# A change to a kernel

A Trainium2 kernel in raw Bass. Each change is traced through the code before it is run; then its result is given, and at the end why.

## The inputs

From the reference program:

~~~python
D_MODEL = 1024
BATCH = 1
SEQ = 256
DEPTH = 2
D_MIX = D_MODEL
N_GROUPS = 4
GROUP_WIDTH = D_MIX // N_GROUPS
HEAD_DIM = 64
N_HEADS_GROUP = GROUP_WIDTH // HEAD_DIM
CONF_KERNEL = 31
SHORT_KERNEL = 3
FFN_KERNEL = 3
D_FF = 2816
BLOCK_Q = 128
RET_CHUNK = 128
ROPE_BASE = 10000.0
NORM_EPS = 1e-6
N_IN_SLICES = 12
D_IN = N_IN_SLICES * GROUP_WIDTH
DEPTH_2 = 1
GRID_W = 64
CTX_LEN = 256
NH_M = 4
DQK_M = D_MODEL // 8
DV_M = D_MODEL // 4
MLSTM_CHUNK = 128
NH_D = 8
DH_D = D_MODEL // 16
Q_BLOCK = 128
N_EXPERTS = 32
TOP_K = 4
D_FF_2 = D_MODEL
SWIGLU_LIMIT = 7.0
SWIGLU_ALPHA = 1.702
EXPERT_BLOCK = 128
SPLIT_SIZES = (NH_M * DQK_M, NH_M * DQK_M, NH_M * DV_M, 4 * NH_M, NH_M * DV_M,
               NH_D * 2 * DH_D, NH_D * 2 * DH_D, NH_D * 2 * DH_D, D_MODEL, D_MODEL)
IN_COLS = sum(SPLIT_SIZES)
_drawn_inputs = setup_inputs
def setup_inputs(seed=0):
    out = dict(first_inputs(seed))
    for name, value in second_inputs(seed + 1).items():
        if name != "x":
            out[name + "_2"] = value
    return out
def setup_inputs(seed=0):
    import zlib
    import numpy as np
    out = dict(_drawn_inputs(seed))
    spreads = {}
    factors = {'conf_ln_b': 4.476,
     'ctx_2': 2.887,
     'ada_b_2': 4.112,
     'norm1_g_2': 8.0,
     'norm2_g_2': 6.953,
     'mlstm_gate_b_2': 2.72,
     'mlstm_norm_g_2': 8.0,
     'diff_lambda_2': 8.0,
     'diff_norm_g_2': 8.0,
     'router_b_2': 8.0,
     'exp_b1_2': 28.921,
     'exp_b2_2': 64.0,
     'final_norm_g_2': 8.979}
    for name, (base, spread) in spreads.items():
        noise = np.random.default_rng([zlib.crc32(name.encode()), seed]).standard_normal(out[name].shape)
        drawn = base * np.exp(spread * noise) if base else spread * noise
        out[name] = jnp.asarray(drawn.astype(out[name].dtype))
    for name, factor in factors.items():
        out[name] = (out[name] * factor).astype(out[name].dtype)
    return out
~~~

## The kernel

This version passes the check below. Parts that the changes do not touch are left out, as marked.

~~~python
from contextlib import ExitStack
import numpy as np
import concourse.bass as bass
from concourse import mybir
F32 = mybir.dt.float32
F32R = mybir.dt.float32r
ALU = mybir.AluOpType
ACT = mybir.ActivationFunctionType
AX = mybir.AxisListType.X
P = 128
T = 256
TT = T // P
D = 1024
KC = D // P
DEPTH = 2
GW = 256
HD = 64
NH = GW // HD
CONF_K = 31
SC_K = 3
# ... lines 21 to 27 left out
CAT_AT = XHAT_AT + 2 * 2048
HALF = 2048
TILE_ORDER = ((0, 0), (1, 0), (0, 1), (1, 1), (2, 0), (2, 1), (3, 0), (3, 1))
ROW_SLICES = (4, 5, 6, 7, 8)
# ... lines 32 to 71 left out
        decay.append(np.concatenate([diag, full, diag], axis=1) * SCALE)
# ... lines 73 to 112 left out
NHM, DQK, DV = 4, 128, 256
ST = 2 * TT
S = ST * P
NHD, DHD = 8, 64
N_EXP, TOP_K = 32, 4
CAP = 64
PAIRS = N_EXP // 2
# ... lines 120 to 130 left out
def shape_constants2():
# ... lines 132 to 142 left out
    first = (d % (2 * nf)) < nf
# ... lines 144 to 185 left out
B2_BANKS = [("CT", i, i) for i in range(4)] + [("XT", i, 4 + i) for i in range(4)]
# ... lines 187 to 202 left out
for _h in range(NHD):
# ... lines 204 to 207 left out
    B2_BANKS += [("O", _h, 5)]
for _g in (0, 1):
    B2_BANKS += ([("pa", 2, 4)] if _g else []) + [("pa", 2 * _g + 1, 7), ("pb", 2 * _g, 6), ("pb", 2 * _g + 1, 5)]
    B2_BANKS += [("BT", i, i) for i in range(4)] if _g == 0 else []
# ... lines 212 to 221 stand in the diff
PACKED_KINDS = [slot for slot in B2_SLOTS if slot[0] not in ("wa", "wb", "wo")]
def bank_rounds(items):
    used, where = [0] * 8, {}
    for kind, i, b in items:
# ... lines 226 to 232 left out
    if key in MOE_WHERE:
        b, n = MOE_WHERE[key]
        return b, l * MOE_FILLS[b] + (DEPTH * LAYER_FILLS[b] + B2_FILLS[b] + n)
    if key in B2_WHERE:
# ... lines 237 to 240 left out
def build_program(nc, w, out):
    with ExitStack() as ctx:
        def sb(name, n, p=P):
            return ctx.enter_context(nc.sbuf_tensor(name, [p, n], F32))
        def sem(name):
            return ctx.enter_context(nc.semaphore(name))
        psum = ctx.enter_context(nc.psum_tensor("psum", [P, 8, 512], F32))
# ... lines 248 to 271 left out
        ident, ones, suffix = cst("ident"), cst("ones"), cst("suffix")
# ... lines 273 to 387 left out
        b1_rows, b1_split = (f(CAT_AT + 2048, 2 * D) for f in (at, split_at))
# ... lines 389 to 394 left out
        xgT = at(mid, KC * P, KC, P)
        pick = at(mid + 1024, TT * P, TT, P)
        pick_gated = at(mid + 1280, TT * P, TT, P)
        spread_T = at(mid + 1536, T)
# ... lines 399 to 401 left out
        actT = at(low, KC * P, KC, P)
        pick_e = split_at(low + 1024, P)
        gT = at(low + 1152, T)
        out_sb = at(CAT_AT, D)
        routed_at = [SPARE]
        def routed(n, *shape):
            a = routed_at[0]
            routed_at[0] += n
            assert routed_at[0] <= SPARE + 1536
            return shaped(const[:, a:a + n], shape)
        n_wide = N_EXP + 4
        logits, others, exps = (routed(TT * n_wide, TT, n_wide) for _ in range(3))
# ... lines 414 to 420 stand in the diff
        small = sb("small", 672)
        small_at = [0]
        def tiny(n, *shape):
            a = small_at[0]
# ... lines 425 to 427 left out
        modT = tiny(64, 32, 2)
        scale1, shift1 = tiny(16, 2, KC), tiny(16, 2, KC)
        scale2 = tiny(KC)
# ... lines 431 to 447 left out
        evacuated = [sem(f"bank{b}_evacuated") for b in range(8)]
# ... lines 449 to 464 left out
        rq_ready, rk_ready, ret_var_ready, ret_std_ready, ret_ready = (
            sem(n) for n in ("rq_ready", "rk_ready", "ret_var_ready", "ret_std_ready", "ret_ready"))
        conf_ready, conf_sq_ready, conf_normed, conf_cat = (
            sem(n) for n in ("conf_conv_ready", "conf_sq_ready", "conf_normed", "conf_cat_ready"))
        sc_cat = sem("sc_cat_ready")
        tap_ready, silu_ready, ff_ready = (sem(n) for n in ("first_tap_ready", "silu_ready", "ff_ready"))
        out_stored = sem("out_stored")
# ... lines 472 to 475 left out
        (early_loaded, ctx_loaded, g_bias_loaded, norm_row_loaded, late_loaded, siluc_ready, scale1_ready, ctx_hat_ready,
         gate_abs_ready, gate_log_ready, gate_ready, cummax_ready, m_neg_ready, decay_exp_ready,
         h_ready, h_normed, lam_sum_ready, lam_exp_ready, qk_ready, row_max_ready, probs_ready,
         attn_ready, b_normed, y_ready) = (sem(n) for n in names)
        pairs_step, mask_ready, exp_ready, gates_ready, passes_ready = (
            sem(n) for n in ("pairs_step", "chosen_ready", "exp_ready", "expert_gates_ready", "passes_ready"))
        picks_ready, sig_ready, hidden_ready, combined, out_ready = (
            sem(n) for n in ("picks_ready", "glu_sigmoid_ready", "hidden_ready", "pair_combined", "out_ready"))
        expert_slot_free, b1_loaded, b2_loaded = sem("expert_slot_free"), sem("b1_rows_loaded"), sem("b2_rows_loaded")
        out_high_ready, out_split_ready = sem("w_out_high_ready"), sem("w_out_split_ready")
        cat_high_ready, cat_split_ready = sem("cat_high_ready"), sem("cat_split_ready")
        third_part_loaded = sem("third_slot_part_loaded")
# ... lines 488 to 496 stand in the diff
            b = i % 2 if i >= 16 else 0
            n = i + 1 if i < 16 else 16 * (b == 0) + (i - 16) // 2 + 1
            return cond_chunks[b], cond_loaded[b], 16 * n
        def bank_of(key):
            return earlier_fills(key, 0)[0]
        def fill(pe, key, l):
            b, n = earlier_fills(key, l)
            pe.wait_ge(evacuated[b], n + 1)
            return psum[:, b, :]
        def take(eng, key, l):
            b, n = earlier_fills(key, l)
            eng.wait_ge(filled[b], n + 1)
            return psum[:, b, :]
        def after_evacuation(eng, key, l):
            b, n = earlier_fills(key, l)
            eng.wait_ge(evacuated[b], n + 2)
# ... lines 513 to 515 left out
        def half_ready(eng, h, l):
            eng.wait_ge(half_loaded[h % RING], 16 * (l * LAYER_ROUNDS + (h // RING + 1)))
# ... lines 518 to 527 left out
        def unit_weights(n, v):
            slot, j = UNITS[n]
            kind, g = LAYER_SLOTS[slot]
            rows = kind == "in" and 2 * g + j // 2 in ROW_SLICES
            n_k = 1 if kind == "down" else 4 if rows else KC
# ... lines 533 to 612 left out
        def place_of(n, odd):
            return (n + 2 * odd) % PAIR_RING
        def expert_place(n, odd):
            s_ = place_of(n, odd)
            if s_ == 1:
# ... lines 618 to 629 stand in the diff
                pair(j + 1, j + 1, 0)
# ... lines 631 to 640 stand in the diff
        def load_mixer_rows(eng, l):
            eng.dma_start(mix_row[:, 0:D], w["norm_mix_post"][l:l + 1, :].partition_broadcast(P)).then_inc(mix_rows_loaded, 16)
            eng.dma_start(mix_row[:, D:], w["ret_norm_g"][l:l + 1, :].partition_broadcast(P)).then_inc(mix_rows_loaded, 16)
        def load_ffn_parameters(eng, l):
            eng.dma_start(cols[:, COL_FFN_PRE:N_COLS], w["cols"][l][:, COL_FFN_PRE:N_COLS]).then_inc(ffn_par_loaded, 16)
            eng.dma_start(ffn_row, w["norm_ffn_post"][l:l + 1, :].partition_broadcast(P)).then_inc(ffn_par_loaded, 16)
# ... lines 647 to 650 left out
        def _(sp):
# ... lines 652 to 676 left out
            def load_cond():
                i = n_cond[0]
                n_cond[0] += 1
                to, loaded, _ = cond_place(i)
# ... lines 681 to 688 left out
            for l in range(DEPTH):
                for n in range(len(LAYER_SLOTS)):
                    load_slot(l, n)
                    if l == 0 and n == 1:
# ... lines 693 to 695 left out
                        sp.dma_start(cond_work[:, 0:2 * D], w["c_rows"].partition_broadcast(P)).then_inc(c_loaded, 16)
# ... lines 697 to 709 left out
            def pair(it, j, odd, part=None):
                for n, (kind, q) in enumerate(PAIR_SLOTS):
                    src = w["exp_w1_2" if kind == "w1" else "exp_w2_2"][j, q]
                    to = expert_place(n, odd)
                    loaded = expert_loaded[place_of(n, odd)]
                    if part == "first" and n == 2:
                        sp.wait_ge(w_split, DEPTH * len(UNITS) + len(B2_UNITS) - 4)
                        sp.dma_start(to[:, 0:2 * HALF], src[:, 0:2 * HALF]).then_inc(third_part_loaded, 16)
                        sp.wait_ge(w_split, DEPTH * len(UNITS) + len(B2_UNITS))
# ... lines 719 to 738 stand in the diff
            for i in range(4):
                t, half = divmod(i, 2)
                cut = slice(512 * half, 512 * half + 512)
                sp.wait_ge(out_ready, i + 1)
                sp.dma_start(out[t * P:(t + 1) * P, cut], xhat[:, t, cut]).then_inc(out_stored, 16)
            sp.wait_ge(out_stored, 64)
        @block.gpsimd
        def _(pool):
# ... lines 747 to 750 left out
            for dst, src in ((flatten(gate_w), w["gate_w_2"]),
# ... lines 752 to 756 left out
                pool.dma_start(dst, src).then_inc(early_loaded, 16)
            pool.dma_start(ctx_row, w["ctx_2"].rearrange("b (t p) d -> p (b t) d", p=P)).then_inc(ctx_loaded, 16)
            for i, c0 in enumerate((2 * D, 5 * D)):
                pool.dma_start(g_rows[:, i, :], w["ada_b_2"][:, c0:c0 + D].partition_broadcast(P)).then_inc(g_bias_loaded, 16)
# ... lines 761 to 775 left out
        def _(act):
# ... lines 777 to 781 left out
            def flat(v):
                return v.rearrange("p a b -> p (a b)")
# ... lines 784 to 810 left out
            def evac(key, l, out_, in_, func=ACT.Copy, **kw):
                nc.scalar.activation(out_, in_, func, **kw).then_inc(evacuated[bank_of(key)], 1)
# ... lines 813 to 953 left out
            def second():
# ... lines 955 to 1094 left out
                                             scale=1.0 / D)
                evac(("R", 3), l, flat(xT[:, 6:8, :]), take(act, ("R", 3), l))
                evac(("LP", 0), l, logit_parts, take(act, ("LP", 0), l)[:, 0:T])
                act.wait_ge(mask_ready, 1)
# ... lines 1099 to 1121 stand in the diff
                        act.wait_ge(combined, 3 * PAIRS * n + (1 + t if half else 0))
                        i = 2 * t + half
                        step(nc.scalar.activation(xhat[:, t, 512 * half:512 * half + 512], psum[:, i, :], ACT.Square,
                                                  accum_out=half_sumsq[:, i:i + 1]), l)
# ... lines 1126 to 1136 left out
        def _(dve):
            n_step = [0]
            def step(ins, l, wait=True):
                n_step[0] += 1
                ins.then_inc(dve_step, 1)
                if wait:
# ... lines 1143 to 1191 left out
            def conditioning(i, v):
                chunk, loaded, n = cond_place(i)
# ... lines 1194 to 1220 left out
            def layer(l):
# ... lines 1222 to 1236 left out
                def conf_taps(lo, hi):
                    for k in range(lo, hi):
                        for c in (0, 1):
                            wk = cols[:, COL_CONF_W + 2 * k + c:COL_CONF_W + 2 * k + c + 1]
                            src = conf_pad[:, c, k:k + T]
# ... lines 1242 to 1298 left out
                for k in range(SC_K):
                    for c in (0, 1):
                        wk = cols[:, COL_SC_W + 2 * k + c:COL_SC_W + 2 * k + c + 1]
                        src = sc_pad[:, c, k:k + T]
                        if k == 0:
                            step(nc.vector.tensor_scalar(sc_c[:, c, :], src, wk, None, ALU.mult), l, wait=False)
                        else:
                            dve.wait_ge(dve_step, n_step[0] - 1)
                            step(nc.vector.scalar_tensor_tensor(out=sc_c[:, c, :], in0=src, scalar=wk,
                                                                in1=sc_c[:, c, :], op0=ALU.mult, op1=ALU.add),
                                 l, wait=k == SC_K - 1 and c == 1)
# ... lines 1310 to 1396 left out
            def second():
# ... lines 1398 to 1720 left out
                for t in range(TT):
                    ins = nc.vector.scalar_tensor_tensor(out=by_pair(pair_slot)[:, t], in0=pairs(b[:, t * N_EXP:(t + 1) * N_EXP]),
                                                         scalar=1.0, in1=pairs(chosen[:, t, :]), op0=ALU.add, op1=ALU.mult)
                    if t == 0:
                        step(ins, l, wait=False)
                ins.then_inc(evacuated[bank_of(("PC", 0))], 1)
                after_evacuation(dve, ("PC", 0), l)
                step(nc.vector.tensor_scalar(pair_slot, pair_slot, -1.0, None, ALU.add), l)
                def expert_gates():
                    dve.wait_ge(exp_ready, 1)
                    step(nc.vector.tensor_tensor(gate_row, exps[:, :, 0:N_EXP], chosen, ALU.mult), l)
                    step(nc.vector.tensor_reduce(gate_sum, gate_row, AX, ALU.add), l)
                    step(nc.vector.reciprocal(gate_inv, gate_sum), l)
                    nc.vector.tensor_tensor(gate_row, gate_row, gate_inv.unsqueeze(2).broadcast_to([P, TT, N_EXP]), ALU.mult
                                            ).then_inc(gates_ready, 1)
                    dve.wait_ge(gates_ready, 1)
                    for t in range(TT):
                        step(nc.vector.tensor_copy(by_pair(pair_gate)[:, t], pairs(gate_row[:, t, :])), l, wait=t == 1)
                def count_passes():
                    b = take(dve, ("CN", 0), l)
                    nc.vector.tensor_reduce(most, b[:, 0:N_EXP], AX, ALU.max).then_inc(evacuated[bank_of(("CN", 0))], 1)
                    after_evacuation(dve, ("CN", 0), l)
                    step(nc.vector.tensor_scalar(n_pass, most, float(CAP), 1.0, ALU.is_gt, ALU.add), l)
                    for k in range(2, T // CAP):
                        step(nc.vector.scalar_tensor_tensor(out=n_pass, in0=most, scalar=float(k * CAP), in1=n_pass,
# ... lines 1746 to 1751 stand in the diff
                        n_pair_step[0] += 1
# ... lines 1753 to 1774 stand in the diff
                        nc.vector.tensor_tensor(b2_rows[0:N_EXP, :], b2_rows[0:N_EXP, :], g_rows[0:N_EXP, 1, :], ALU.mult
                                                ).then_inc(b2_scaled, 1)
                        low_ = slice(N_EXP, 2 * N_EXP)
                        dve.wait_ge(b1_high_ready, 1)
                        nc.vector.tensor_tensor(b1_split[low_, :], b1_rows[low_, :], b1_high[low_, :], ALU.subtract
                                                ).then_inc(b1_split_ready, 1)
                    for n in (0, 1):
                        nc.vector.tensor_scalar(glu[n], take(dve, ("GLU", n), it), LIMIT, None, ALU.min
                                                ).then_inc(evacuated[bank_of(("GLU", n))], 1)
                        nc.vector.tensor_scalar(lin[n], take(dve, ("LIN", n), it), LIMIT, -LIMIT, ALU.min, ALU.max
                                                ).then_inc(evacuated[bank_of(("LIN", n))], 1)
                        after_evacuation(dve, ("LIN", n), it)
                        pair_step(nc.vector.scalar_tensor_tensor(out=lin[n], in0=lin[n], scalar=1.0, in1=glu[n],
                                                                 op0=ALU.add, op1=ALU.mult))
                        dve.wait_ge(sig_ready, 2 * it + (n + 1))
# ... lines 1790 to 1801 stand in the diff
                    for half in (0, 1):
                        cut = slice(512 * half, 512 * half + 512)
                        nc.vector.scalar_tensor_tensor(out=xhat[:, t, cut], in0=psum[:, 2 * t + half, :],
                                                       scalar=rinv[:, t:t + 1], in1=final_row[:, cut],
# ... lines 1806 to 1811 left out
        def _(pe):
            def mm(out_, lhsT, rhs, first=True, last=True):
                return nc.tensor.matmul(out_, lhsT, rhs, start=first, stop=last)
            def done(ins, key):
                ins.then_inc(filled[bank_of(key)], 1)
# ... lines 1817 to 1820 left out
            def transposed(key0, l, n, rows=xhat, wait=True):
# ... lines 1822 to 1834 left out
            def turn(key, l, t):
# ... lines 1836 to 1848 left out
            def diagonal_scores(key, l, keysT, queries, c):
                rows = [slice(HD * m, HD * m + HD) for m in (0, 1)]
# ... lines 1851 to 1855 left out
            def tokens_down(key, l, n, lhs, ks, first, last, free, banks=range(4)):
                wt = slot_ready(pe, n, l, 4)
# ... lines 1858 to 1866 left out
            def second():
# ... lines 1868 to 1884 left out
                def column_units_by_rows(b, kind, s):
                    units = []
                    for k in range(KC):
                        if k % 2 == 0:
                            pe.wait_ge(u_ready, k // 2 + 1)
                        for c in (0, 1):
                            if k == 0:
                                units.append(next_unit(kind, s, c))
                            for i, (a, v) in enumerate(PASSES):
                                ins = nc.tensor.matmul(b[:, c * T:(c + 1) * T], units[c][a][:, k, :], u_split[v][:, k, T:],
                                                       start=k + c + i == 0, stop=k == KC - 1 and i == 2,
                                                       skip_group_check=True)
# ... lines 1897 to 1942 left out
                def token_rows(key, s, tiles, second=None, within_first=None):
                    skip_slot(key, s)
                    for j in range(4):
# ... lines 1946 to 1948 left out
                        order = list(enumerate(tiles))
                        if j == 0 and within_first:
                            order = order[2:] + order[:2]
# ... lines 1952 to 2068 left out
                for h in range(NHD):
                    pe.wait_ge(qk_ready, h + 1)
                    for i in range(4):
                        t, m = divmod(i, 2)
                        b = fill(pe, ("S", 4 * h + i), l)
                        rows = slice(DHD * m, DHD * m + DHD)
# ... lines 2075 to 2154 left out
                pe.sem_inc(combined, 2)
                def start_sum(i):
                    t, n = divmod(i, 2)
                    fill(pe, ("YM", i), l)
                    sum_up(i, ident, x[:, t, 512 * n:512 * n + 512], True)
# ... lines 2160 to 2162 left out
                for kk in (0, 1):
                    for i in (2 * kk, 2 * kk + 1):
                        after_evacuation(pe, ("R", i), l)
                    for q in range(4):
# ... lines 2167 to 2172 stand in the diff
                for t in range(TT):
                    ins = mm(b[:, t * N_EXP:(t + 1) * N_EXP], logit_parts[:, t * P:(t + 1) * P], cst2("pick"))
                done(ins, ("L", 0))
                start_sum(2)
# ... lines 2177 to 2179 left out
                before = cst2("before")
                mm(b[:, 0:N_EXP], before, chosen[:, 0, :])
                mm(b[:, N_EXP:2 * N_EXP], ones, chosen[:, 0, :], True, False)
                done(mm(b[:, N_EXP:2 * N_EXP], before, chosen[:, 1, :], False, True), ("PC", 0))
# ... lines 2184 to 2206 stand in the diff
                            k = 4 * g + c
# ... lines 2208 to 2278 stand in the diff
                                              wt[xx](k, 512 * n, 512 * n + 512), q + k == 0, q + k == 4)
                                if xx and q and k == 3:
# ... lines 2281 to 2293 stand in the diff
                        if rows_of and k % 2 == 0:
                            after_evacuation(pe, (rows_of, k // 2), l)
                            after_evacuation(pe, (rows_of, 4 + k // 2), l)
                        for i, (a, v) in enumerate(PASSES):
                            ins = mm(b, wu[a][:, k, :], hT_split[:, v, k, :], k + i == 0, k == KC - 1 and i == 2)
                    return ins
                def project(s):
                    for i in (2 * s, 2 * s + 1):
                        b = fill(pe, ("s", i), l)
                        for j in (0, 1):
# ... lines 2304 to 2308 left out
                            else:
                                for c in (0, 1):
                                    for k in range(4):
                                        for q, (a, v) in enumerate(PASSES):
                                            ins = nc.tensor.matmul(
                                                b[:, c * T:(c + 1) * T], hT_split[:, v, 4 * j + k, c * P:(c + 1) * P],
                                                wu[a][:, k, :], start=j + c + k + q == 0, stop=j == 1 and k == 3 and q == 2,
                                                skip_group_check=True)
# ... lines 2317 to 2359 left out
                for c in (0, 1):
                    b = fill(pe, ("SB", c), l)
                    for h in (2 * c, 2 * c + 1):
                        pe.wait_ge(sb_attn, NH * l + h + 1)
                        rows = slice((h % 2) * HD, (h % 2 + 1) * HD)
# ... lines 2365 to 2410 left out
                for n in range(MIX_UNITS, len(UNITS) - 2):
# ... lines 2412 to 2415 left out
                    last = item_of_layer_unit(n) is not None
# ... lines 2417 to 2462 left out
    return np.ascontiguousarray(np.concatenate([chunks(inputs[n]) for n in names], axis=2))
def pack_cols2(inputs):
    ada = np.asarray(inputs["ada_b_2"])[0].reshape(6, D)[[0, 1, 3, 4]].reshape(-1)
    flat = np.concatenate([np.asarray(inputs["norm1_g_2"])[0], np.asarray(inputs["norm2_g_2"])[0], ada])
# ... lines 2467 to 2471 left out
def pack_columns(a, width):
# ... lines 2473 to 2475 left out
    n = len(lead)
    return np.ascontiguousarray(a.transpose(*range(n), n + 2, n + 1, n, n + 3)).reshape(*lead, -1, P, KC * width)
def pack_rows(a, n_k):
    a = np.asarray(a)
# ... lines 2480 to 2488 stand in the diff
def pack_weights(inputs):
    up = pack_columns(np.asarray(inputs["ffn_up"]), 256).reshape(DEPTH, 2, FFC // 2, P, HALF)
    w_in2 = np.asarray(inputs["w_in_2"])[0]
    by_slot = []
# ... lines 2493 to 2497 left out
    gates = w_in2[:, W_IN2_COLS["gates"]:W_IN2_COLS["gates"] + 16]
    return dict(
        w_in=pack_columns(inputs["w_in"], 256), ffn_up=np.ascontiguousarray(up.transpose(0, 2, 1, 3, 4)),
        w_out=pack_rows(inputs["w_out"], 2), ffn_down=pack_rows(inputs["ffn_down"], 2),
# ... lines 2502 to 2509 stand in the diff
    import concourse.bacc as bacc
    from concourse.bass_utils import run_bass_kernel_spmd
    nc = bacc.Bacc("TRN2", target_bir_lowering=False, num_devices=1, dynamic_dma_scratch_size=4096)
    arrays = {n: np.ascontiguousarray(a) for n, a in inputs.items() if n not in PACKED}
# ... lines 2514 to 2521 left out
~~~

## The check

Each version is built for the chip and then run in the instruction-level simulator with its race detector on. The run must end, and the outputs must be finite and agree with the reference within bounds. A version can fail by a data race, a semaphore race, a deadlock, NaN or inf, wrong values, a read of memory that it has not written, or a refusal by the build. The simulator fills memory that was never written with NaN and refuses most reads of bytes that still belong to an earlier tile. The race detector takes semaphore waits and drains, with what follows from them, as order. Queue order serves between TensorE's matmuls and transposes, except in the row-tile case below; on another engine it does not order a compute instruction's write after an earlier compute instruction's read, whatever the distance. It also counts as data races, when nothing orders them, two engines on one PSUM bank and 32-partition quadrant, reads included; two matmuls from different row tiles of one tiling mode into one bank and quadrant; and two Pool instructions in which different Q7 cores both read or both write the same 16 partitions, the cores being counted from each operand's start partition. A wait on an engine's compute instruction covers its earlier compute instructions. Most reads of SBUF or PSUM bytes last written under another tensor's name are refused, padding included.

## Change 1, to the kernel above

~~~diff
--- before.py
+++ after.py
@@ -212,10 +212,10 @@
     B2_BANKS += [("wa", 2 * _g, 0), ("wa", 2 * _g + 1, 1), ("wb", 2 * _g, 2), ("wb", 2 * _g + 1, 3)]
 B2_BANKS += [("LB", 0, 0)] + [("wo", i, 4 + i) for i in range(4)]
 B2_BANKS += [("R", i, i) for i in range(4)]
-B2_BANKS += [("LP", 0, 4), ("L", 0, 5), ("PC", 0, 6), ("CN", 0, 7), ("gT", 0, 0)]
+B2_BANKS += [("LP", 0, 4), ("L", 0, 5), ("PC", 0, 6), ("CN", 0, 7)]
 B2_BANKS += [("YM", i, i) for i in range(4)]
 MOE_BANKS = [("G", 0, 4), ("G", 1, 5), ("GLU", 0, 6), ("LIN", 0, 7), ("GLU", 1, 4), ("LIN", 1, 5),
-             ("ST", 0, 6), ("AT2", 0, 7), ("OUT", 0, 4), ("OUT", 1, 5), ("AT2", 1, 6)]
+             ("ST", 0, 6), ("AT2", 0, 7), ("OUT", 0, 6), ("OUT", 1, 7), ("AT2", 1, 4)]
 PAIR_SLOTS = [("w1", q) for q in range(4)] + [("w2", q) for q in range(2)]
 PLACE_OF_HALF = (8, 9, 10, 11, 7)
 PAIR_RING = 4
@@ -414,7 +414,8 @@
         top8 = routed(TT * 8, TT, 8)
         neg_top, gate_sum, gate_inv = routed(TT), routed(TT), routed(TT)
         chosen, gate_row = routed(TT * N_EXP, TT, N_EXP), routed(TT * N_EXP, TT, N_EXP)
-        pair_gate, pair_slot = routed(TT * N_EXP), routed(TT * N_EXP)
+        pair_gate, padded_slot = routed(TT * N_EXP), routed(TT * N_EXP + 4)
+        pair_slot = padded_slot[:, 0:TT * N_EXP]
         most, n_pass = routed(1), routed(1)
         logit_bias, router_scaled = routed(N_EXP), routed(KC * N_EXP, KC, N_EXP)
         passes = ctx.enter_context(nc.sbuf_tensor("passes", [P, 1], mybir.dt.int32))
@@ -488,9 +489,10 @@
         b1_high_ready, b1_split_ready = sem("b1_high_ready"), sem("b1_split_ready")
         L2 = DEPTH
         x_half_ready, router_ready = sem("x_half_ready"), sem("router_ready")
-        b2_scaled, last_rows_loaded = sem("b2_scaled"), {(n, k): sem(f"last_slot{n}_row{k}_loaded") for n in (3, 4, 5) for k in range((1, 3, 3)[n - 3])}
+        b2_scaled, first_pick_ready = sem("b2_scaled"), sem("first_pick_ready")
+        last_half_loaded, last_rows_loaded = sem("last_slot4_half_loaded"), [sem(f"last_slot5_row{k}_loaded") for k in range(3)]
         u_high_ready, u_ready = sem("u_high_ready"), sem("u_ready")
-        first_half_free, first_half_loaded = sem("first_half_slot_free"), sem("first_half_slot_loaded")
+        first_rows_free, first_rows_loaded = sem("first_slots_rows_free"), sem("first_slots_rows_loaded")
         ab_high_ready, y_high_ready, y_split_ready = sem("ab_high_ready"), sem("y_high_ready"), sem("y_split_ready")
         cond_loaded, cond_done = [sem(f"cond_chunk{b}_loaded") for b in (0, 1)], sem("cond_chunk_done")
         def cond_place(i):
@@ -618,12 +620,14 @@
                 return fourth_slot
             at = 4 * HALF * {0: 0, 2: 2, 3: 1}[s_]
             return slots[:, at:at + 4 * HALF]
-        def expert_slot(pe, it, odd, n, n_k, wait=True):
+        def expert_slot(pe, it, odd, n, wait=True):
             if wait:
                 pe.wait_ge(expert_loaded[place_of(n, odd)], 24 * it + (16 * ((n + 6 * odd) // PAIR_RING + 1) - 24 * odd))
-            rows = expert_place(n, odd).rearrange("p (x k n) -> p x k n", x=2, k=n_k)
-            return [lambda k, c0, c1, xx=xx: rows[:, xx, k, c0:c1] for xx in (0, 1)]
-        def over_pairs(eng, pair):
+            rows = expert_place(n, odd).rearrange("p (k x n) -> p k x n", x=2, k=4)
+            return [lambda k, c0, c1, xx=xx: rows[:, k, xx, c0:c1] for xx in (0, 1)]
+        def over_pairs(eng, pair, begin=None):
+            if begin:
+                begin(0, 0, "first")
             pair(0, 0, 0, "first")
             with eng.Fori(1, PAIRS - 1, 2) as j:
                 pair(j, j, 1)
@@ -631,10 +635,15 @@
             pair(PAIRS - 1, PAIRS - 1, 1, "last")
             eng.wait_ge(passes_ready, 1)
             n = eng.value_load(passes[0:1, 0:1], min_val=1, max_val=T // CAP)
-            with eng.If(n > 1), eng.Fori(1, n) as r:
-                with eng.Fori(0, PAIRS - 1, 2) as j:
-                    pair(r * PAIRS + j, j, 0)
-                    pair(r * PAIRS + j + 1, j + 1, 1)
+            with eng.If(n > 1):
+                if begin:
+                    begin(PAIRS, 0)
+                with eng.Fori(1, n) as r:
+                    with eng.Fori(0, PAIRS - 2, 2) as j:
+                        pair(r * PAIRS + j, j, 0)
+                        pair(r * PAIRS + j + 1, j + 1, 1)
+                    pair(r * PAIRS + (PAIRS - 2), PAIRS - 2, 0)
+                    pair(r * PAIRS + (PAIRS - 1), PAIRS - 1, 1, "turn")
             return n
         def load_mixer_columns(eng, l):
             eng.dma_start(cols[:, 0:COL_FFN_PRE], w["cols"][l][:, 0:COL_FFN_PRE]).then_inc(mix_cols_loaded, 16)
@@ -719,20 +728,28 @@
                         sp.dma_start(to[:, 2 * HALF:], src[:, 2 * HALF:]).then_inc(loaded, 16)
                         continue
                     elif part == "first" and n == 4:
-                        to, src = (v.rearrange("p (x h n) -> p x h n", x=2, h=2) for v in (to, src))
-                        sp.wait_ge(first_half_free, 1)
-                        sp.dma_start(to[:, :, 0, :], src[:, :, 0, :]).then_inc(first_half_loaded, 16)
+                        rows = lambda k: slice(2 * D * k, 2 * D * (k + 1))
+                        for k in range(3):
+                            sp.wait_ge(first_rows_free, k + 1)
+                            sp.dma_start(to[:, rows(k)], src[:, rows(k)]).then_inc(first_rows_loaded, 16)
                         sp.wait_ge(expert_slot_free, 6 * it + (n + 1))
-                        sp.dma_start(to[:, :, 1, :], src[:, :, 1, :]).then_inc(loaded, 16)
+                        sp.dma_start(to[:, rows(3)], src[:, rows(3)]).then_inc(loaded, 16)
+                        continue
+                    elif part == "first" and n == 5:
+                        sp.wait_ge(first_rows_free, 4)
+                        sp.dma_start(to[:, 0:2 * HALF], src[:, 0:2 * HALF]).then_inc(first_rows_loaded, 16)
+                        sp.wait_ge(expert_slot_free, 6 * it + (n + 1))
+                        sp.dma_start(to[:, 2 * HALF:], src[:, 2 * HALF:]).then_inc(loaded, 16)
                         continue
                     else:
                         sp.wait_ge(expert_slot_free, 6 * it + (n + 1))
-                    if part == "last" and n >= 3:
-                        n_k = 2 if n == 3 else 4
-                        to, src = (v.rearrange("p (x k n) -> p x k n", x=2, k=n_k) for v in (to, src))
-                        for k in range(n_k):
-                            sp.dma_start(to[:, :, k, :], src[:, :, k, :]
-                                         ).then_inc(last_rows_loaded[n, k] if k < n_k - 1 else loaded, 16)
+                    if part == "last" and n == 4:
+                        sp.dma_start(to[:, 0:2 * HALF], src[:, 0:2 * HALF]).then_inc(last_half_loaded, 16)
+                        sp.dma_start(to[:, 2 * HALF:], src[:, 2 * HALF:]).then_inc(loaded, 16)
+                    elif part == "last" and n == 5:
+                        for k in range(4):
+                            rows = slice(2 * D * k, 2 * D * (k + 1))
+                            sp.dma_start(to[:, rows], src[:, rows]).then_inc(last_rows_loaded[k] if k < 3 else loaded, 16)
                     else:
                         sp.dma_start(to, src).then_inc(loaded, 16)
             over_pairs(sp, pair)
@@ -1099,23 +1116,31 @@
                 for t in range(TT):
                     ins = nc.scalar.activation(exps[:, t, 0:N_EXP], logits[:, t, 0:N_EXP], ACT.Exp, bias=neg_top[:, t:t + 1])
                 ins.then_inc(exp_ready, 1)
-                def pair(it, j, odd, part=None):
+                def gathered(it):
                     b = take(act, ("G", 0), it)
                     for k in range(4):
                         ins = nc.scalar.activation(xgT[:, k, :], b[:, k * P:(k + 1) * P], ACT.Identity,
                                                    scale=scale2[:, k:k + 1], bias=modT[:, 2 * KC + k, 0:1])
                     ins.then_inc(evacuated[bank_of(("G", 0))], 1)
+                def begin(it, j, part=None):
+                    gathered(it)
+                def pair(it, j, odd, part=None):
                     if part == "first":
-                        evac(("gT", 0), l, gT[0:N_EXP, :], take(act, ("gT", 0), l)[0:N_EXP, 0:T])
                         act.wait_ge(b1_loaded, 32)
                         nc.scalar.activation(b1_high[N_EXP:2 * N_EXP, :], b1_rows[N_EXP:2 * N_EXP, :], ACT.Copy).then_inc(b1_high_ready, 1)
                         nc.scalar.activation(b1_split[0:N_EXP, :], b1_rows[0:N_EXP, :], ACT.Copy).then_inc(b1_split_ready, 1)
                     for n in (0, 1):
                         after_evacuation(act, ("GLU", n), it)
                         nc.scalar.activation(sig[n], glu[n], ACT.Sigmoid, scale=ALPHA).then_inc(sig_ready, 1)
-                    evac(("ST", 0), it, spread_T, take(act, ("ST", 0), it)[:, 0:T])
-                    evac(("AT2", 0), it, flat(actT[:, 0:4, :]), take(act, ("AT2", 0), it))
-                n = over_pairs(act, pair)
+                        if n == 0:
+                            b = take(act, ("ST", 0), it)
+                            if part == "first":
+                                nc.scalar.activation(gT[0:N_EXP, :], b[0:N_EXP, T:2 * T], ACT.Copy)
+                            evac(("ST", 0), it, spread_T, b[:, 0:T])
+                            evac(("AT2", 0), it, flat(actT[:, 0:4, :]), take(act, ("AT2", 0), it))
+                    if part != "last":
+                        gathered(it + 1)
+                n = over_pairs(act, pair, begin)
                 load_root_table()
                 for half in (0, 1):
                     for t in range(TT):
@@ -1746,6 +1771,21 @@
                                                             op0=ALU.is_gt, op1=ALU.add), l)
                     nc.vector.tensor_copy(passes[:, :], n_pass).then_inc(passes_ready, 1)
                 slots4 = iota.unsqueeze(1).broadcast_to([P, 4, CAP])
+                to_slots = lambda v: v.rearrange("p t (x s) -> p (t x) s", x=2)
+                def chosen_rows(four):
+                    return nc.vector.tensor_tensor(to_slots(pick), slots4, four.unsqueeze(2).broadcast_to([P, 4, CAP]), ALU.is_equal)
+                def gathered(it):
+                    b = take(dve, ("G", 1), it)
+                    for k in range(4):
+                        ins = nc.vector.tensor_scalar(xgT[:, 4 + k, :], b[:, k * P:(k + 1) * P], scale2[:, 4 + k:5 + k],
+                                                      modT[:, 2 * KC + 4 + k, 0:1], ALU.mult, ALU.add)
+                    ins.then_inc(evacuated[bank_of(("G", 1))], 1)
+                def begin(it, j, part=None):
+                    chosen_rows(pair_slot[:, 4 * j:4 * j + 4]).then_inc(first_pick_ready, 1)
+                    dve.wait_ge(first_pick_ready, 1 if part == "first" else 2)
+                    if part == "first":
+                        expert_gates()
+                    gathered(it)
                 def pair(it, j, odd, part=None):
                     n_pair_step = [0]
                     def pair_step(ins):
@@ -1753,22 +1793,18 @@
                         ins.then_inc(pairs_step, 1)
                         dve.wait_ge(pairs_step, 5 * it + n_pair_step[0])
                     four = pair_slot[:, bass.ds(4 * j, 4)]
-                    to_slots = lambda v: v.rearrange("p t (x s) -> p (t x) s", x=2)
-                    pair_step(nc.vector.tensor_tensor(to_slots(pick), slots4, four.unsqueeze(2).broadcast_to([P, 4, CAP]),
-                                                      ALU.is_equal))
-                    if part == "first":
-                        expert_gates()
                     nc.vector.tensor_copy(pick_e.rearrange("p (x s) -> p x s", x=2),
                                           cst2("pick")[:, bass.ds(2 * j, 2)].unsqueeze(2).broadcast_to([P, 2, CAP]))
                     pair_step(nc.vector.tensor_scalar(four, four, -float(CAP), None, ALU.add))
                     nc.vector.tensor_tensor(to_slots(pick_gated), to_slots(pick),
                                             pair_gate[:, bass.ds(4 * j, 4)].unsqueeze(2).broadcast_to([P, 4, CAP]),
                                             ALU.mult).then_inc(picks_ready, 1)
-                    b = take(dve, ("G", 1), it)
-                    for k in range(4):
-                        ins = nc.vector.tensor_scalar(xgT[:, 4 + k, :], b[:, k * P:(k + 1) * P], scale2[:, 4 + k:5 + k],
-                                                      modT[:, 2 * KC + 4 + k, 0:1], ALU.mult, ALU.add)
-                    ins.then_inc(evacuated[bank_of(("G", 1))], 1)
+                    if part == "last":
+                        n_pair_step[0] += 1
+                        dve.sem_inc(pairs_step, 1)
+                    else:
+                        dve.wait_ge(picks_ready, it + 1)
+                        pair_step(chosen_rows(pair_slot[:, 0:4] if part == "turn" else padded_slot[:, bass.ds(4 * j + 4, 4)]))
                     if part == "first":
                         count_passes()
                         dve.wait_ge(b2_loaded, 16)
@@ -1790,12 +1826,14 @@
                         nc.vector.tensor_tensor(act_[n], lin[n], sig[n], ALU.mult).then_inc(hidden_ready, 1)
                     nc.vector.tensor_copy(flatten(actT[:, 4:8, :]), take(dve, ("AT2", 1), it)
                                           ).then_inc(evacuated[bank_of(("AT2", 1))], 1)
+                    if part != "last":
+                        gathered(it + 1)
                     for n in (0, 1):
                         cut = slice(512 * n, 512 * n + 512)
                         nc.vector.tensor_tensor(out_sb[:, cut], take(dve, ("OUT", n), it), g_rows[:, 1, cut], ALU.mult
                                                 ).then_inc(evacuated[bank_of(("OUT", n))], 1)
                     dve.sem_inc(pairs_step, 1)
-                n = over_pairs(dve, pair)
+                n = over_pairs(dve, pair, begin)
                 dve.wait_ge(combined, 3 * PAIRS * n + 2)
                 for t in range(TT):
                     inverse_rms(8 * L2 + t + 5, t)
@@ -2167,6 +2205,7 @@
                         k = 4 * kk + q
                         ins = mm(b[32 * q:32 * q + 32, 0:T], router_scaled[:, k, :], xT[:, k, :], kk == 0, kk == 1)
                 done(ins, ("LP", 0))
+                start_sum(0)
                 start_sum(1)
                 after_evacuation(pe, ("LP", 0), l)
                 b = fill(pe, ("L", 0), l)
@@ -2184,23 +2223,15 @@
                 b = fill(pe, ("CN", 0), l)
                 mm(b[:, 0:N_EXP], ones, chosen[:, 0, :], True, False)
                 done(mm(b[:, 0:N_EXP], ones, chosen[:, 1, :], False, True), ("CN", 0))
-                def expert_gates_turned():
-                    pe.wait_ge(gates_ready, 1)
-                    b = fill(pe, ("gT", 0), l)
-                    for t in range(TT):
-                        ins = nc.tensor.transpose(b[0:N_EXP, t * P:(t + 1) * P], gate_row[:, t, :], ident)
-                    done(ins, ("gT", 0))
-                def add_biases():
-                    after_evacuation(pe, ("gT", 0), l)
+                def add_biases(sums):
                     pe.wait_ge(b2_scaled, 1)
-                    for i in range(4):
+                    for i in sums:
                         t, n = divmod(i, 2)
                         sum_up(i, gT[0:N_EXP, t * P:(t + 1) * P], b2_rows[0:N_EXP, 512 * n:512 * n + 512])
                 def part_mm(b, xx, lhs, rhs, first=False, last=False):
                     rows = slice(CAP * xx, CAP * (xx + 1))
                     return nc.tensor.matmul(b[rows, :], lhs[:, rows], rhs, start=first, stop=last, skip_group_check=True)
-                def pair(it, j, odd, part=None):
-                    pe.wait_ge(pairs_step, 5 * it + 1)
+                def gather(it):
                     for g in (0, 1):
                         b = fill(pe, ("G", g), it)
                         for c in range(4):
@@ -2208,71 +2239,80 @@
                             for t in range(TT):
                                 ins = mm(b[:, c * P:(c + 1) * P], xhat[:, t, k * P:(k + 1) * P], pick[:, t, :], t == 0, t == 1)
                         done(ins, ("G", g))
-                    banks = [("GLU", 0, 0), ("LIN", 0, D), ("GLU", 1, 512), ("LIN", 1, D + 512)]
-                    after_evacuation(pe, ("G", 0), it)
-                    for q in range(4):
-                        if q == 2:
-                            after_evacuation(pe, ("G", 1), it)
-                        by_rows = q == 3 and part == "last"
-                        wt = expert_slot(pe, it, odd, q, 2, not by_rows)
-                        if part == "first" and q == 2:
-                            pe.wait_ge(third_part_loaded, 16)
-                        order = ([(k, i) for k in (0, 1) for i in range(4)] if q < 3 or by_rows else
-                                 [(k, i) for i in range(4) for k in (0, 1)])
-                        for k, i in order:
-                            if by_rows and i == 0:
-                                pe.wait_ge(last_rows_loaded[q, k], 16) if k == 0 else expert_slot(pe, it, odd, q, 2)
-                            key, n, c0 = banks[i]
-                            end_of_bank = q == 3 and k == 1
-                            if q + k == 0:
-                                fill(pe, (key, n), it)
-                            for xx in (0, 1):
-                                ins = part_mm(psum[:, bank_of((key, n)), :], xx, xgT[:, 2 * q + k, :],
-                                              wt[xx](k, c0, c0 + 512), q + k == 0, end_of_bank)
-                                if xx and end_of_bank:
-                                    done(ins, (key, n))
-                                elif xx and (k, i) == (1, 3):
-                                    ins.then_inc(expert_slot_free, 1)
-                                elif part == "first" and xx and (q, k, i) == (0, 0, 3):
-                                    ins.then_inc(first_half_free, 1)
-                        if q == 0 and part == "first":
-                            expert_gates_turned()
-                        if q == 2:
-                            pe.wait_ge(picks_ready, it + 1)
-                            if part == "first":
-                                pe.wait_ge(b1_split_ready, 2)
-                            for key, n, c0 in banks:
-                                nc.tensor.matmul(psum[:, bank_of((key, n)), :], pick_e[0:2 * N_EXP, :],
-                                                 b1_split[0:2 * N_EXP, c0:c0 + 512], start=False, stop=False, skip_group_check=True)
-                    b = fill(pe, ("ST", 0), it)
-                    nc.tensor.transpose(b[:, 0:P], pick_gated[:, 0, :], ident).then_inc(expert_slot_free, 1)
-                    done(nc.tensor.transpose(b[:, P:T], pick_gated[:, 1, :], ident), ("ST", 0))
-                    if part == "first":
-                        start_sum(0)
-                        add_biases()
+                def begin(it, j, part=None):
+                    pe.wait_ge(first_pick_ready, 1 if part == "first" else 2)
+                    gather(it)
+                def pair(it, j, odd, part=None):
                     def hidden_transposed(n):
                         pe.wait_ge(hidden_ready, 2 * it + (n + 1))
                         b = fill(pe, ("AT2", n), it)
                         for c in range(4):
                             ins = nc.tensor.transpose(b[:, c * P:(c + 1) * P], act_[n][:, c * P:(c + 1) * P], ident)
                         done(ins, ("AT2", n))
-                    hidden_transposed(0)
+                    def gather_next():
+                        pe.wait_ge(pairs_step, 5 * it + 2)
+                        gather(it + 1)
+                    after_evacuation(pe, ("G", 0), it)
+                    for q in range(4):
+                        n, kh = divmod(q, 2)
+                        banks = [("GLU", n), ("LIN", n)]
+                        if q == 1:
+                            after_evacuation(pe, ("G", 1), it)
+                        wt = expert_slot(pe, it, odd, q)
+                        if part == "first" and q == 2:
+                            pe.wait_ge(third_part_loaded, 16)
+                        for k in range(4):
+                            for i, key in enumerate(banks):
+                                if kh + k == 0:
+                                    fill(pe, key, it)
+                                for xx in (0, 1):
+                                    ins = part_mm(psum[:, bank_of(key), :], xx, xgT[:, 4 * kh + k, :],
+                                                  wt[xx](k, 512 * i, 512 * i + 512), kh + k == 0)
+                                    if xx and (k, i) == (3, 1):
+                                        ins.then_inc(expert_slot_free, 1)
+                                    elif part == "first" and xx and i and (q, k) in ((0, 0), (0, 1), (0, 2), (1, 1)):
+                                        ins.then_inc(first_rows_free, 1)
+                        if kh == 1:
+                            if n == 0:
+                                pe.wait_ge(picks_ready, it + 1)
+                                if part == "first":
+                                    pe.wait_ge(b1_split_ready, 2)
+                            for key, c0 in zip(banks, (512 * n, D + 512 * n)):
+                                done(nc.tensor.matmul(psum[:, bank_of(key), :], pick_e[0:2 * N_EXP, :],
+                                                      b1_split[0:2 * N_EXP, c0:c0 + 512], start=False, stop=True,
+                                                      skip_group_check=True), key)
+                        if q == 2:
+                            b = fill(pe, ("ST", 0), it)
+                            for t in range(TT):
+                                ins = nc.tensor.transpose(b[:, t * P:(t + 1) * P], pick_gated[:, t, :], ident)
+                            if part == "first":
+                                pe.wait_ge(gates_ready, 1)
+                                for t in range(TT):
+                                    ins = nc.tensor.transpose(b[0:N_EXP, T + t * P:T + (t + 1) * P], gate_row[:, t, :], ident)
+                            done(ins, ("ST", 0))
+                            hidden_transposed(0)
+                        if part == "last" and q < 2:
+                            add_biases((2 * q, 2 * q + 1))
                     after_evacuation(pe, ("AT2", 0), it)
                     for n in (0, 1):
                         fill(pe, ("OUT", n), it)
                     for q in (0, 1):
-                        by_rows = part == "last"
-                        wt = expert_slot(pe, it, odd, 4 + q, 4, not by_rows)
-                        if part == "first" and q == 0:
-                            pe.wait_ge(first_half_loaded, 16)
+                        by_rows = q == 1 and part == "last"
+                        if part == "last" and q == 0:
+                            pe.wait_ge(last_half_loaded, 16)
+                        if part == "first":
+                            pe.wait_ge(first_rows_loaded, 48 + 16 * q)
+                        wt = expert_slot(pe, it, odd, 4 + q, not by_rows and (part, q) != ("last", 0))
                         if q:
                             after_evacuation(pe, ("AT2", 1), it)
                         order = ([(k, n) for k in range(4) for n in (0, 1)] if q == 0 or by_rows else
                                  [(k, n) for n in (0, 1) for k in range(4)])
                         for k, n in order:
                             if by_rows and n == 0:
-                                pe.wait_ge(last_rows_loaded[4 + q, k], 16) if k < 3 else expert_slot(pe, it, odd, 4 + q, 4)
-                            if (q, k, n) == (0, 2, 0):
+                                pe.wait_ge(last_rows_loaded[k], 16) if k < 3 else expert_slot(pe, it, odd, 5)
+                            if part == "last" and (q, k, n) == (0, 2, 0):
+                                expert_slot(pe, it, odd, 4)
+                            if (q, k, n) == (0, 3, 0):
                                 hidden_transposed(1)
                             for xx in (0, 1):
                                 ins = part_mm(psum[:, bank_of(("OUT", n)), :], xx, actT[:, 4 * q + k, :],
@@ -2281,13 +2321,15 @@
                                     done(ins, ("OUT", n))
                                 elif xx and (k, n) == (3, 1):
                                     ins.then_inc(expert_slot_free, 1)
+                        if part != "last" and q == (part == "first"):
+                            gather_next()
                     after_evacuation(pe, ("ST", 0), it)
                     for n in (0, 1):
                         after_evacuation(pe, ("OUT", n), it)
                         for t in range(TT):
                             ins = sum_up(2 * t + n, spread_T[:, t * P:(t + 1) * P], out_sb[:, 512 * n:512 * n + 512])
                             ins.then_inc(combined if n + t else expert_slot_free, 1)
-                over_pairs(pe, pair)
+                over_pairs(pe, pair, begin)
             def layer(l):
                 def column_unit(b, wu, rows_of=None):
                     for k in range(KC):
@@ -2480,9 +2522,12 @@
     lead, n = a.shape[:-2], a.ndim - 2
     a = a.reshape(*lead, -1, n_k, P, a.shape[-1])
     return np.ascontiguousarray(a.transpose(*range(n), n, n + 2, n + 1, n + 3)).reshape(*lead, -1, P, n_k * a.shape[-1])
-def pack_pairs(a):
-    a = a.reshape(PAIRS, 2, -1, P, 2 * HALF)
-    return np.ascontiguousarray(a.transpose(0, 2, 3, 1, 4)).reshape(PAIRS, -1, P, 4 * HALF)
+def pack_first(a):
+    a = np.asarray(a)[0].reshape(PAIRS, 2, 2, 4, P, 2, 2, 512)
+    return np.ascontiguousarray(a.transpose(0, 6, 2, 4, 3, 1, 5, 7)).reshape(PAIRS, 4, P, 4 * HALF)
+def pack_second(a):
+    a = np.asarray(a)[0].reshape(PAIRS, 2, 2, 4, P, D)
+    return np.ascontiguousarray(a.transpose(0, 2, 4, 3, 1, 5)).reshape(PAIRS, 2, P, 4 * HALF)
 def pack_row_halves(a):
     a = np.asarray(a).reshape(2, 4, P, -1, 512)
     return np.ascontiguousarray(a.transpose(3, 0, 2, 1, 4)).reshape(-1, 2, P, 4 * 512)
@@ -2502,8 +2547,8 @@
         w_in_2=np.stack(by_slot), gate_w_2=pack_columns(gates, 16)[0], ada_wT_2=pack_conditioning(inputs["ada_w_2"]),
         w_branch_a_2=pack_columns(inputs["w_branch_a_2"], 256).reshape(2, 2, P, HALF),
         w_branch_b_2=pack_columns(inputs["w_branch_b_2"], 256).reshape(2, 2, P, HALF),
-        w_out_2=pack_row_halves(inputs["w_out_2"]), exp_w1_2=pack_pairs(pack_rows(inputs["exp_w1_2"], 2)[0]),
-        exp_w2_2=pack_pairs(pack_rows(inputs["exp_w2_2"], 4)[0]))
+        w_out_2=pack_row_halves(inputs["w_out_2"]), exp_w1_2=pack_first(inputs["exp_w1_2"]),
+        exp_w2_2=pack_second(inputs["exp_w2_2"]))
 PACKED = ("norm_mix_pre", "norm_ffn_pre", "conf_dw_w", "conf_dw_b", "conf_ln_g", "conf_ln_b", "sc_conv_w", "ffn_conv_w",
           "c_2", "c_ctx_2", "ada_w_2", "norm1_g_2", "norm2_g_2")
 def kernel(**inputs):
~~~

### Trace

1. Hunks in order.
- Bank tables: `("gT", 0, 0)` is gone; OUT moves to banks 6 and 7, and AT2 1 to bank 4.
- `padded_slot` has 68 columns, and `pair_slot` is its first 64.
- Semaphores: `first_pick_ready`, `last_half_loaded` and a list `last_rows_loaded` of 3 arrive; `first_rows_free/loaded` replace the half pair.
- `expert_slot` uses a (k x n) layout; `over_pairs` gains `begin` and a "turn" pair.
- SP: first-pair slots 4 and 5 load in parts, as do last-pair slots 4 and 5.
- ACT and DVE: the gather evacuation for it+1 moves into pair it; gT is copied out of the ST bank.
- PE: `start_sum(0)` moves earlier, biases are added in the last pair, the first layer goes column half by column half, and the next gather is issued early.
- Host packing: `pack_first` and `pack_second`.

2. Do the packed weights match their reads? `pack_first` gives (pair, n, kh, P, k, x, i, 512), so a slot is 4·2·2·512 = 8192 = `4 * HALF`. `expert_slot` reads k=4, x=2 and 1024 columns, and `wt[xx](k, 512 * i, ...)` takes glu or lin. Row 512·kh + 128·k matches `xgT[:, 4 * kh + k, :]`. `pack_second` gives (pair, q, P, k, x, D), matching `actT[:, 4 * q + k, :]`. The values agree.

3. Bank rounds.
- Bank 4: G0, GLU1, AT2 1.
- Bank 5: G1, LIN1.
- Bank 6: GLU0, ST, OUT0.
- Bank 7: LIN0, AT2 0, OUT1.

PE issues G0, G1, then GLU0/LIN0 (q=0,1), then GLU1/LIN1 (q=2), ST, AT2 0, q=3, OUT0/OUT1, AT2 1 at (0,3,0), then G0/G1 of it+1. Each bank's order equals its table order, so `fill` and `take` counts hold. The gather for it+1 finds bank 4 behind AT2 1, whose evacuation `fill` awaits.

4. Can the engines block one another? In pair 0 ACT does sig 0, then gT, ST and AT2 0, then sig 1. PE fills ST after q=2 and AT2 0 once `hidden_ready` is 1, which DVE gives after sig 0. GLU1/LIN1 finish at q=3 and DVE evacuates them. DVE then takes AT2 1, then G1 of it+1, then OUT. PE issues `gather_next()` before waiting for OUT's evacuation. No cycle appears.

5. `pairs_step`: four (1), next pick (2, or the `sem_inc` in "last"), lin 0 (3), lin 1 (4), final (5). That is five per pair, and PE waits for `5 * it + 2`. The write of `pick` for the next pair follows `dve.wait_ge(picks_ready, it + 1)`, which covers DVE's own read. PE's reads of `pick` are covered because DVE has already taken G1 of this pair. The widest dynamic slice, 4·14+4 to 64, is real data; if a bound of 15 were assumed, column 68 is still inside the padding.

6. `expert_slot_free` per pair: four at (k, i) = (3, 1), one for OUT q=0, and one from the first `sum_up`. The total is six, as before, since the increment on ST's transpose is replaced by the one at q=3. Each place still gets exactly one `loaded` increment of 16 per load, part loads included: row 3 or the second half carries it. The formula `24 * it + ...` holds.

7. gT now lives from pair 0 to pair 15. It sits at `low + 1152`, after `pick_e`, so neither `actT` (0 to 1024) nor `pick_e` (to 1152) overlaps it. PE waited for ST's evacuation in pair 0, and gT's copy is an earlier ACT instruction. The placement of `act_`, `glu` and `b2_rows` is left out. `start_sum(0)` follows the R evacuations already awaited in the kk loop.

8. Are the bytes of the first pair's partial loads free? Slot 4 goes to place 0, and row k waits for `first_rows_free` ≥ k + 1. PE increments after q=0, k=0, 1, 2 with i=1 and xx=1, so all 2048 columns of that row are finished. Slot 5 goes to place 1, and its first half (rows 0 and 1) waits for 4, which comes at (q, k) = (1, 1). The destinations are free.

9. Are the arrivals distinguished? `first_rows_loaded` receives four DMAs of 16: rows 0, 1 and 2 of slot 4, then `sp.dma_start(to[:, 0:2 * HALF], src[:, 0:2 * HALF]).then_inc(first_rows_loaded, 16)` for slot 5. PE waits for `48 + 16 * q`, so 48 at q=0 and 64 at q=1. The 48 is meant as the three rows of slot 4. Does anything hold the fourth DMA back until those three have landed, or until PE has passed 48? Before it SP waits only for `expert_slot_free` 5 and `first_rows_free` 4, both incremented by PE matmuls during q=0 and q=1 of the first layer. Neither follows from a DMA completion. PE reaches its wait for 48 only after q=3, ST and AT2 0, so the fourth DMA is normally issued before it.

10. Does the shared issuing engine order them? The Trainium skill's DMA page says completion on a queue is not FIFO per issuing engine, that two DMAs in flight on one semaphore can fill each other's count, and that one semaphore per in-flight slot is needed. For example, rows 0 and 1 give 32, row 2 gives 8 and slot 5's half gives 8, which makes 48 with part of row 2 absent. The wait for 48 can thus be met by different increments.

11. Does another wait close it? `expert_slot(pe, 0, 0, 4)` waits for 32 on place 0's `expert_loaded`, which only row 3's DMA raises. That says nothing of rows 0 to 2. The wait for 64 at q=1 is the full total, but it comes after `wt[xx](k, ...)` has read rows 0 to 2 at q=0. Nothing closes it.

12. Remaining places: the last pair gives its half and each of its rows 0 to 2 a separate semaphore (`last_half_loaded`, `last_rows_loaded[k]`), so those waits are exact. `third_part_loaded` has one DMA. The second `begin` waits for `first_pick_ready` 2, with the first increment long since awaited.

13. The one fault found is the wait for 48 on `first_rows_loaded`, open to slot 5's increments in pair 0 on every run. The values, banks and other counts trace clean. The likeliest report is the semaphore race; reading unlanded rows as a data race is its consequence. A pass would need the simulator to treat DMAs of one queue as completing in order.

Verdict before the run: it fails with a semaphore race (chance of passing: 17 in 100).

### Result

The version failed with a semaphore race.

~~~text
SemaphoreRace: PE (I-13611) waits for semaphore $224 first_slots_rows_loaded >= 48, which can be met by SP (I-456) (incremented it to 16), SP (I-458) (incremented it to 32), SP (I-460) (incremented it to 48) and also by SP (I-458) (incremented it to 32), SP (I-460) (incremented it to 48), SP (I-464) (incremented it to 64): on hardware the wait may pass after either.
~~~

## Trying a fix

Steps 9 to 11 found this: slot 5's half (I-464) also raises `first_rows_loaded`, so PE's wait for 48 need not mean rows I-456, I-458 and I-460. The half gets its own semaphore; holding its DMA back until PE has passed 48 would undo the early load.

~~~diff
--- before.py
+++ after.py
@@ -494,4 +494,5 @@
         u_high_ready, u_ready = sem("u_high_ready"), sem("u_ready")
         first_rows_free, first_rows_loaded = sem("first_slots_rows_free"), sem("first_slots_rows_loaded")
+        first_slot5_half_loaded = sem("first_slot5_half_loaded")
         ab_high_ready, y_high_ready, y_split_ready = sem("ab_high_ready"), sem("y_high_ready"), sem("y_split_ready")
         cond_loaded, cond_done = [sem(f"cond_chunk{b}_loaded") for b in (0, 1)], sem("cond_chunk_done")
@@ -738,5 +739,5 @@
                     elif part == "first" and n == 5:
                         sp.wait_ge(first_rows_free, 4)
-                        sp.dma_start(to[:, 0:2 * HALF], src[:, 0:2 * HALF]).then_inc(first_rows_loaded, 16)
+                        sp.dma_start(to[:, 0:2 * HALF], src[:, 0:2 * HALF]).then_inc(first_slot5_half_loaded, 16)
                         sp.wait_ge(expert_slot_free, 6 * it + (n + 1))
                         sp.dma_start(to[:, 2 * HALF:], src[:, 2 * HALF:]).then_inc(loaded, 16)
@@ -2302,5 +2303,5 @@
                             pe.wait_ge(last_half_loaded, 16)
                         if part == "first":
-                            pe.wait_ge(first_rows_loaded, 48 + 16 * q)
+                            pe.wait_ge(first_slot5_half_loaded if q else first_rows_loaded, 16 if q else 48)
                         wt = expert_slot(pe, it, odd, 4 + q, not by_rows and (part, q) != ("last", 0))
                         if q:
~~~

Only rows 0 to 2 now raise `first_rows_loaded`, so 48 is their full total, and 16 on the new semaphore is slot 5's half alone. The semaphore count stays within what the earlier version used, since the change dropped more than it added. The remaining risk is a second fault hidden behind this race, perhaps in memory whose placement is left out, such as gT's longer life. Chance of passing: 80 in 100.

The patched version passed the check.

The run confirms that the patch cures the fault: the race is gone and none shows behind it. It gives up no overlap, since the DMAs and the events they wait for are unchanged; the cost is one semaphore. It was not run on a chip. The forecast's doubt about gT's longer life rested on left-out lines, and the check found nothing there. The printed lines show no other place to mend.

## Why change 1 failed

The rule comes from the message: a wait must not be open to different sets of increments. Before the change, `first_half_loaded` was raised by a single DMA and waited for at 16, its full total, so no other load could stand in.

The skill's DMA page warns of exactly such shared counts leaving stale data. On a chip the harm of this one stays unclear. Before reading, PE also waits for 32 on place 0's `expert_loaded`, which row 3's later DMA completes. The page says each increment lands after every earlier write of its SDMA engine, and a 128-partition load uses all 16. That probably protects rows 0 to 2; it was not run on a chip.

The trace in hindsight. Steps 9 and 10 decided it: four DMAs of 16 on one semaphore, a wait for 48, and no hold on the fourth. The message confirms both.

Step 11 is false in two places. "only row 3's DMA raises" `expert_loaded`: slot 0's load raises it to 16, and row 3 brings 32. "That says nothing of rows 0 to 2": by the DMA page's strongly ordered increments, row 3's full count on the same 16 engines follows their earlier writes. Step 13's "reading unlanded rows as a data race is its consequence" falls with that.

Step 9's "Neither follows from a DMA completion" is false as worded: those matmuls come after PE's waits for the loads of slots 0 and 1. What holds is that neither follows from the completion of rows 0 to 2. Step 9 also relies on four earlier `expert_slot_free` increments in left-out lines, and step 7 names unseen placements. The patched version, with those lines unchanged, shows no fault in the banks, layouts and pick order that the check finds.

To carry over. When a load is split into partial DMAs that share a semaphore, check for each wait below the final total whether every later DMA's increment is ordered after that wait, or after the increments that the wait counts. If it is ordered after neither, it can stand in for a missing one. Then give the later part its own semaphore, or order its DMA after one of the two.
